# A change to a kernel

A Trainium2 kernel in raw Bass. Each change is traced through the code before it is run; then its result is given, and at the end why.

## The inputs

From the reference program:

~~~python
D_MODEL = 1024
BATCH = 1
SEQ = 512
DEPTH = 2
DEC_BATCH = 8
DEC_SEQ = 8
PAST_LEN = 256
PAGE_SIZE = 128
N_A = DEPTH // 2
N_B = DEPTH - N_A
CONV_W = 31
N_HEADS = 16
N_KV = 4
GROUP = N_HEADS // N_KV
HEAD_DIM = D_MODEL // N_HEADS
KV_W = N_KV * HEAD_DIM
Q_W = N_HEADS * HEAD_DIM
L_CMP = 32
STRIDE = 16
CMP_R = L_CMP // STRIDE
CMP_HID = 2 * HEAD_DIM
L_SEL = 64
TOP_N = 16
WINDOW = 512
Q_BLK = 128
D_FF = (8 * D_MODEL + 3 * 256 - 1) // (3 * 256) * 256
N_MOD = 6 * DEPTH + 4
EPS = 1e-6
FORCE = 1e3
NEG = -1e30
kernel_name = 'yoco_conformer_nsa_decoder_step'
~~~

The reference program's inputs, by name, type and shape:

~~~text
x_prompt: float32 [1, 512, 1024]
x_sample: float32 [8, 8, 1024]
cache_kv: float32 [20, 128, 4, 4, 64]
page_table: int32 [8, 2]
state_win: float32 [8, 256, 2, 4, 64]
state_conv: float32 [1, 8, 30, 1024]
c_prompt: float32 [1, 1024]
c_sample: float32 [8, 1024]
w_ada: float32 [1024, 16384]
b_ada: float32 [16384]
norm_g: float32 [2, 2, 1024]
conv_w_pw1: float32 [1, 1024, 2048]
conv_b_pw1: float32 [1, 2048]
conv_w_dw: float32 [1, 31, 1024]
conv_b_dw: float32 [1, 1024]
conv_ln_g: float32 [1, 1024]
conv_ln_b: float32 [1, 1024]
conv_w_pw2: float32 [1, 1024, 1024]
ffn_w_up: float32 [2, 1024, 5632]
ffn_w_down: float32 [2, 2816, 1024]
kv_norm_g: float32 [1024]
w_kv: float32 [1024, 1536]
w_cmp1: float32 [2, 32, 64, 128]
w_cmp2: float32 [2, 128, 64]
pe_cmp: float32 [2, 32, 64]
nsa_w_in: float32 [1, 1024, 1072]
nsa_w_o: float32 [1, 1024, 1024]
final_norm_g: float32 [1024]
~~~

## The kernel

This version passes the check below. Parts that the changes do not touch are left out, as marked.

~~~python
from contextlib import ExitStack
import concourse.bass as bass
from concourse import mybir
F32 = mybir.dt.float32
F32R = mybir.dt.float32r
I32 = mybir.dt.int32
ACT = mybir.ActivationFunctionType
ALU = mybir.AluOpType
AX = mybir.AxisListType
P = 128
D = 1024
DC = D // P
TP = 512
NB, NT = 8, 8
TS = NB * NT
T = TP + TS
HT = T // 2
CW = 31
# ... lines 19 to 34 left out
NORMS = [(R_NG, 0, 1), (R_NG + 8, 3, 4), (R_KVG, 12, 13), (R_NG + 16, 6, 7), (R_NG + 24, 9, 10), (R_FING, 14, 15)]
# ... lines 36 to 47 left out
    for hf in range(2):
# ... lines 49 to 64 left out
STEPS = (CW + 3) // 4
# ... lines 66 to 69 left out
STRIP = 512
N_STRIP = 16 * D // STRIP
STRIPS_FIRST = 4
# ... lines 73 to 80 left out
RING_ADA = 3
# ... lines 82 to 146 left out
def build(nc, a, o, c):
    ctx = ExitStack()
    with ctx:
        sems = {}
        def S(name):
            if name not in sems:
                sems[name] = ctx.enter_context(nc.semaphore(name))
            return sems[name]
        base = [(nc.sbuf_base + 31) // 32 * 32]
        def at(name, shape, off, dt=F32):
            return nc.alloc_sbuf_tensor_at(name, shape, dt, offset=off)
        def place(name, shape, dt=F32):
            n = 4
            for s in shape[1:]:
                n *= s
            off = base[0]
            base[0] += (n + 31) // 32 * 32
            return at(name, shape, off, dt)
# ... lines 165 to 206 left out
        mods = place("mods", [P, 16 * DC, 1 + NB])
        rA = region(RING_ADA * 4 * STRIP * 4)
        ada = at("ada", [P, RING_ADA, 4, STRIP], rA)
# ... lines 210 to 224 left out
        assert o3 + 1312 <= rA + RING_ADA * 4 * STRIP * 4
# ... lines 226 to 235 left out
        Cw = [at(f"Cw{i}", [P, 2, 512], off_) for i, off_ in enumerate((rW + 14336, rW + 22528, rT))]
        rR2 = region(T * 4)
        r = at("r", [P, T], rR2)
        oTs = at("oTs", [P, DC, TS], rR2)
# ... lines 240 to 248 stand in the diff
        stage = at("stage", [P, 2, D], rG)
        P2 = at("P2", [P, 8, 2 * NKV, TP // 16], rG)
        vc_s = at("vc_s", [NCS, NB, NKV, HD], rG)
        taps4 = at("taps4", [P, 2, 4, STEPS, 32], rG)
        ident = place("ident", [P, P])
        ones = place("ones", [P, P])
        vT = place("vT", [P, R_END])
        wdT = place("wdT", [P, CW * DC])
        rB = region(P * 4)
# ... lines 258 to 264 stand in the diff
        acoef = place("acoef", [P, DC, 1 + NB])
        epst = place("epst", [P, 1])
        scrap = place("scrap", [P, 1])
        distc = place("distc", [P, 4, NCP])
        maskc = place("maskc", [P, NCP])
        tmask = place("tmask", [P, NT])
        tabc = place("tabc", [P, NCS])
        rtmp = place("rtmp", [P, 2, TS])
        pgt = place("pgt", [1, NB * NPG], I32)
        qsc = place("qsc", [P, DC])
        slk = place("slk", [P, NH])
        nminS = place("nminS", [P, 2, 3])
        sumsS = place("sumsS", [P, 2, 3])
        wgtS = place("wgtS", [P, 2, 3])
        assert base[0] <= nc.sbuf_usable_end, (base[0], nc.sbuf_usable_end)
        ps = ctx.enter_context(nc.psum_tensor("ps", [P, 8, 512], F32))
# ... lines 281 to 285 left out
        def half(t_, h):
            return t_[:, h * HT:(h + 1) * HT]
        def statsh(h):
            return ps[:, 6 + h, 0:HT]
# ... lines 290 to 296 stand in the diff
        raw_in = [S(f"raw_in{i}") for i in range(RING)]
        hi_ready, lo_ready = S("hi_ready"), S("lo_ready")
        tile_done, tile_free = S("tile_done"), S("tile_free")
        ada_in = [S(f"ada_in{i}") for i in range(3)]
        ada_used, ada_row, ada_tr, ada_ev = S("ada_used"), S("ada_row"), S("ada_tr"), S("ada_ev")
# ... lines 302 to 307 left out
        def load_unit(sp, u, shift=0):
# ... lines 309 to 311 left out
            sp.dma_start(raw[:, slot, 0:K, 0:w], src[:, :, bass.ds(c0 + shift, w)]).then_inc(raw_in[slot], 16)
        def load_ada(sp, n):
            if n >= RING_ADA:
                sp.wait_ge(ada_used, n - RING_ADA + 1)
            c0, k0 = ORDER[n // 2] * STRIP, n % 2 * 4
            sp.dma_start(ada[:, n % RING_ADA], wada[:, k0:k0 + 4, c0:c0 + STRIP]).then_inc(ada_in[n % RING_ADA], 16)
        SPLIT_AHEAD = 3
        xi_rows = [P, P, P, P, TS, 120, 120]
# ... lines 320 to 330 left out
        CMP_PLAN = {0: [], 1: [], 2: [("bias", 0), ("turn", 0), ("turn", 1)], 3: [("turn", 2), ("turn", 3)],
# ... lines 332 to 339 left out
                mine = [b for b in range(NB) if TURN[("s_oturn", b, 0)] % 2 == par]
                if mine:
                    turned(eng, ("s_oturn", mine[-1], 0))
        block = ctx.enter_context(nc.Block())
# ... lines 344 to 350 stand in the diff
                while n_ada < min(n, 2 * N_STRIP):
                    load_ada(sp, n_ada)
                    n_ada += 1
            u_next = 0
            def unit():
                nonlocal u_next
                if u_next >= RING:
                    sp.wait_ge(lo_ready, u_next - RING + 1)
                load_unit(sp, u_next)
# ... lines 360 to 371 left out
            strips(2 * (STRIPS_FIRST + STRIPS_AHEAD) + RING_ADA)
# ... lines 373 to 378 left out
            def plain(to):
                nonlocal u_next
                while u_next < to:
                    sp.wait_ge(lo_ready, u_next - RING + 1)
                    load_unit(sp, u_next)
                    u_next += 1
            for layer in range(2):
                if layer:
                    plain(U_WO)
                    for b in range(NB):
                        if b < 2:
                            sp.wait_ge(tile_done, U_WO)
                        elif b == 2:
                            sp.wait_ge(S("gs_dve"), 2)
                            sp.wait_ge(S("pt_pe"), TURN[("p_gates", 0, 0)] + 1)
                        else:
                            sp.wait_ge(S("s_pv"), b - 2)
# ... lines 396 to 402 left out
                        sp.dma_start(Cw[b % 3][:], win_rows[b]).then_inc(S(f"s_in{b % 3}"), 16)
                    sp.wait_ge(S("s_pv"), NB)
                    plain(U_WO + RING)
                for hf in range(2):
                    u0 = U_FFN[layer] + hf * F_UNITS
                    plain(u0)
                    n = 2 * LOOP_PAIRS
                    with sp.Fori(0, LOOPS) as i:
                        for k in range(n):
                            sp.wait_ge(lo_ready, i * n + (u0 + k - RING + 1))
                            load_unit(sp, u0 + k, shift=i * (LOOP_PAIRS * P))
# ... lines 414 to 417 left out
        def _(pool):
# ... lines 419 to 434 left out
            nc.gpsimd.memset(cpad[:], 0.0).then_inc(S("const"), 1)
            nc.gpsimd.memset(u_p[:, :, 0:CW - 1], 0.0).then_inc(S("const"), 1)
            pool.dma_start(pgt[:], a["page_table"].rearrange("b n -> (b n)").unsqueeze(0)).then_inc(S("pg_in"), 16)
# ... lines 438 to 454 stand in the diff
                pool.dma_start(o["conv_sample"][0, :, CW - 1 - NT + t, :], stage[NB * t:NB * t + NB, 1, :]).then_inc(S("cr_out"), 16)
            pool.wait_ge(tile_done, U_PW2 + 1)
            pool.wait_ge(ada_ev, 16 * DC)
# ... lines 458 to 472 left out
            for b in range(NB):
                if b == 2:
                    for n in range(1 + NB):
                        pool.wait_ge(tile_done, U_FFN[0] + 6 * (n + 1))
                        if n == 0:
                            pool.dma_start(o["conv_sample"][0, :, 0:CW - 1 - NT, :],
                                           a["state_conv"][0, :, NT:CW - 1, :]).then_inc(S("thru"), 16)
# ... lines 480 to 498 left out
            for tb in range(5):
# ... lines 500 to 504 left out
                else:
                    pool.dma_start(kvs, stage[0:TS, 0, :]).then_inc(S("kv_out0"), 16)
# ... lines 507 to 515 left out
            for what, n, _x in ATT:
                if what == "weigh":
                    L = P * (KVI(n)[1] + 1)
                    pool.wait_ge(S("pw"), n + 1)
                    for s in (0, 2, 4, 6, 1, 3, 5, 7):
                        nc.gpsimd.tensor_tensor(Pp[:, n % 2, s, 0:L], Pp[:, n % 2, s, 0:L],
                                                wgt[:, n % 2, s:s + 1].to_broadcast([P, L]), ALU.mult).then_inc(S("scaled"), 1)
                elif what == "s_weigh":
                    pool.wait_ge(S("s_wgt"), n + 1)
                    for br in range(2):
                        nc.gpsimd.tensor_tensor(Ps[:, n % 2, br, :], Ps[:, n % 2, br, :],
                                                wgtS[:, n % 2, 1 + br:2 + br].to_broadcast([P, NKS]),
                                                ALU.mult).then_inc(S("s_scaled"), 1)
            for tb in range(5):
                n = P if tb < 4 else TS
# ... lines 531 to 539 left out
        def _(act):
            A = nc.scalar.activation
            def split_hi(u, ub=None):
                if u >= NU:
                    return
                K, w = UNITS[u][2], UNITS[u][4]
                if ub is None:
                    act.wait_ge(raw_in[u % RING], 16 * (u // RING + 1))
                    if u >= RING:
                        act.wait_ge(tile_done, u - RING + 1)
                else:
                    i, n = ub
                    act.wait_ge(raw_in[u % RING], i * (16 * n // RING) + 16 * (u // RING + 1))
                    act.wait_ge(tile_done, i * n + (u - RING + 1))
                A(wh[:, u % RING, 0:K, 0:w], raw[:, u % RING, 0:K, 0:w], ACT.Copy).then_inc(hi_ready, 1)
# ... lines 555 to 568 stand in the diff
                A(halves(r[:]), stats0, ACT.Sqrt, scale=1.0 / D, bias=epst[:]).then_inc(S("st_rms"), 1)
            def square(g, m):
                act.wait_ge(x_upd, DC * HALF_RES[g] + m + 1)
                if m >= 2:
# ... lines 573 to 581 left out
            def root_half(g, h):
                act.wait_ge(S("st_ck"), 2 * g + h + 1)
                A(half(r, h), statsh(h), ACT.Sqrt, scale=1.0 / D, bias=epst[:]).then_inc(S("st_rms"), 1)
            def hi_half(g, h, cc):
# ... lines 586 to 589 left out
                A(dst[:, cc, h * HT:h * HT + n], t2[:, cc % 2, h * HT:h * HT + n], ACT.Identity,
                  bias=mods[:, NORMS[k][1] * DC + cc, 0:1]).then_inc(S("n_hi"), 1)
            def end_stage(g):
# ... lines 593 to 598 left out
                split_hi(u + SPLIT_AHEAD)
# ... lines 600 to 610 left out
                if g == 3:
                    for tb in range(2):
                        act.wait_ge(S("f_pe"), tb + 1)
                        A(stage[:, tb].rearrange("p (b f) -> p b f", b=2), ps[:, 2 * tb:2 * tb + 2, :], ACT.Copy).then_inc(S("fe_act"), 1)
                else:
                    act.wait_ge(S("n_s"), 3 * g + 3)
                    A(Hh[:, :, TP:T], fs[:], ACT.Copy).then_inc(S("n_hi"), 1)
                for cc in range(DC):
                    hi_half(g, 1, cc)
            def norm3_hi():
                act.wait_ge(tile_done, U_IN)
                act.wait_ge(S("n3_s"), 3)
                A(Hh[:, :, TP:T], fs[:], ACT.Copy).then_inc(S("n3_hi"), 1)
                for cc in range(DC):
                    act.wait_ge(S("n3_t"), cc + 1)
                    A(Hh[:, cc, 0:TP], t2[:, cc % 2, 0:TP], ACT.Identity,
                      bias=mods[:, NORMS[3][1] * DC + cc, 0:1]).then_inc(S("n3_hi"), 1)
# ... lines 628 to 643 left out
            A(cpad[:, :, 0:1 + NB], ps[:, 6, 0:72].rearrange("p (b k) -> p k b", k=DC), ACT.Copy).then_inc(S("vec_act"), 1)
            def block_out(bk, at_=1):
                act.wait_ge(S("xi_pe"), bk + 1)
# ... lines 647 to 650 left out
                else:
                    dst = u_s[:, 4 * at_:4 * at_ + 4, 0:CW - 1, 4 * (bk - 5):4 * (bk - 4)].rearrange("p c t b -> p c b t")
                    src = src.rearrange("p c (b t) -> p c b t", b=4)
                A(dst, src, ACT.Copy).then_inc(S("xi_act"), 1)
# ... lines 655 to 658 left out
                block_out(bk)
            act.wait_ge(S("xi_dve"), 5)
            act.wait_ge(S("xi_act"), 5)
            square0(0, 4)
# ... lines 663 to 674 stand in the diff
                act.wait_ge(S("n0_s"), 3 * q + 3)
                A(Hh[:, 4 * q:4 * q + 4, TP:T], fs[:, 4 * q:4 * q + 4], ACT.Copy).then_inc(S("n0_hi"), 1)
            def norm0_hi(cc):
                act.wait_ge(S("n0_t"), cc + 1)
                A(Hh[:, cc, 0:TP], t2[:, cc % 2, 0:TP], ACT.Identity, bias=mods[:, cc, 0:1]).then_inc(S("n0_hi"), 1)
# ... lines 680 to 689 stand in the diff
                norm0_hi(cc)
            for h in range(2):
                block_out(5, h)
            def sample_rows(j):
                if j == 0:
                    act.wait_ge(S("wd4"), 2)
                    act.wait_ge(S("xi_act"), 9)
                act.wait_ge(tile_free, 2 * (j + 1))
                if j:
                    act.wait_ge(S("cs_pe"), j)
                for g in range(4):
                    for sh in range(4):
                        n = (CW - 1 + NT - sh) * NB
                        A(us4[32 * sh:32 * sh + 32, g, 0:n], u_s[32 * g:32 * g + 32, j, sh:, :].rearrange("p t b -> p (t b)"),
# ... lines 704 to 710 stand in the diff
                for k in range(2):
                    u = 2 * j + k
                    if STRIP_PLAN[u] > 1:
                        strip_out(s_, s_ - 1)
                        s_ += 1
                    if k == 1:
# ... lines 717 to 721 left out
                        A(halves(t2[:, j % 2, :]), tile(u), ACT.Sigmoid,
                          bias=vT[:, R_B1 + DC + j:R_B1 + DC + j + 1]).then_inc(S("sig"), 1)
                    if u == 1:
                        split_hi(3)
# ... lines 726 to 729 left out
                    if u:
                        split_hi(u + SPLIT_AHEAD)
# ... lines 732 to 745 left out
            A(stage[0:CW - 1, 0, :].rearrange("p (b f) -> p b f", b=2), ps[0:CW - 1, 0:2, :], ACT.Copy).then_inc(S("cr_ev"), 1)
            A(stage[0:TS, 1, :].rearrange("p (b f) -> p b f", b=2), ps[0:TS, 2:4, :], ACT.Copy).then_inc(S("cr_ev"), 1)
            act.wait_ge(S("ln_pe"), DC)
            A(halves(mu[:]), stats0, ACT.Copy, scale=1.0 / D).then_inc(S("ln_mu"), 1)
# ... lines 750 to 753 left out
            A(halves(r[:]), stats0, ACT.Sqrt, scale=1.0 / D, bias=epst[:]).then_inc(S("ln_rms"), 1)
            strip_out(s_, s_ - 1)
            s_ += 1
            for cc in range(DC):
                act.wait_ge(S("ln_t"), cc + 1)
                A(y[:, cc, :], t2[:, cc % 2, :], ACT.Silu, scale=vT[:, R_LNG + cc:R_LNG + cc + 1],
                  bias=vT[:, R_LNB + cc:R_LNB + cc + 1]).then_inc(S("ln_s"), 1)
                act.wait_ge(S("ln_s"), cc + 1)
                A(Hh[:, cc, :], y[:, cc, :], ACT.Copy).then_inc(S("ln_hi"), 1)
# ... lines 763 to 770 left out
            def ffn(layer):
                act.wait_ge(S("n_lo"), 17 * (1 if layer == 0 else 3))
                for hf in range(2):
                    u0 = U_FFN[layer] + hf * F_UNITS
                    q0 = (2 * layer + hf) * FHC
                    for p in range(FHC):
# ... lines 777 to 785 left out
                        A(ah[:, p, :], t, ACT.Copy).then_inc(S("ff_hi"), 1)
# ... lines 787 to 793 left out
            def cmp_turn(b):
# ... lines 795 to 797 left out
                A(CPv[:, :, b % 4].rearrange("p f h n -> p h n f"),
                  ps[:, 7, :].rearrange("p (h n f) -> p h n f", h=NKV, f=8), ACT.Copy).then_inc(S("cp_act"), 1)
            def cmp_hidden(g2):
                n = 4 * NKV * NCS
                for t in range(2):
# ... lines 803 to 806 left out
                    A(dst, ps[:, 6 + t, 0:n], ACT.Silu, bias=peb[:, t:t + 1]).then_inc(S("hc"), 1)
            def cmp_bias():
                act.wait_ge(S("hp_pe"), 1)
                A(peb[:], ps[:, 6, 0:2], ACT.Copy).then_inc(S("hc"), 1)
                act.wait_ge(S("hc"), 1)
            def cmp_prompt():
                for t in range(2):
                    act.wait_ge(S("hp_pe"), 2 + t)
                    A(t2[:, 0, P * t:P * t + G * NCP], ps[:, 6 + t, 0:G * NCP], ACT.Silu, bias=peb[:, t:t + 1]).then_inc(S("hc"), 1)
# ... lines 816 to 828 left out
            def rows_out(k):
# ... lines 830 to 838 left out
                A(dst, src, ACT.Copy).then_inc(S("rt_ev"), 1)
                if g3:
                    A(vrow[0:n, tb, g3 - 1].rearrange("p h d -> p (h d)"), src[:, 256:512], ACT.Copy).then_inc(S("rt_ev"), 1)
# ... lines 842 to 935 left out
        def _(dve):
            V = nc.vector
            def split_lo(u):
                if u >= NU:
                    return
                K, w = UNITS[u][2], UNITS[u][4]
                dve.wait_ge(hi_ready, u + 1)
                V.tensor_tensor(wl[:, u % RING, 0:K, 0:w], raw[:, u % RING, 0:K, 0:w],
                                wh[:, u % RING, 0:K, 0:w].bitcast(F32), ALU.subtract).then_inc(lo_ready, 1)
            def per_seq(ap):
                return ap.unsqueeze(3).to_broadcast([P, DC, NB, NT])
            def coefficients(k, n):
                g0, sh, sc = NORMS[k]
# ... lines 949 to 967 left out
            def residual_lo(g, m):
                gt = GATES[HALF_RES[g]] * DC + m
                dve.wait_ge(S("tile_half"), 2 * g + m - DC + 3)
                V.scalar_tensor_tensor(x[:, m, 0:HT], tile(end_unit(g) + m - DC + 2)[:, 0, :], mods[:, gt, 0:1],
                                       x[:, m, 0:HT], ALU.mult, ALU.add).then_inc(S("x_half"), 1)
            def residual_hi(g, m):
# ... lines 974 to 977 left out
                V.tensor_tensor(rtmp[:, m % 2, :].rearrange("p (b t) -> p b t", b=NB),
                                t[:, 1, HT - TS:HT].rearrange("p (b t) -> p b t", b=NB),
                                mods[:, gt, 1:].unsqueeze(2).to_broadcast([P, NB, NT]), ALU.mult).then_inc(S("r_s"), 1)
                V.scalar_tensor_tensor(x[:, m, HT:TP], t[:, 1, 0:TP - HT], mods[:, gt, 0:1], x[:, m, HT:TP],
                                       ALU.mult, ALU.add).then_inc(tile_free, 1)
                dve.wait_ge(S("r_s"), DC * rs + m + 1)
                V.tensor_tensor(x[:, m, TP:T], x[:, m, TP:T], rtmp[:, m % 2, :], ALU.add).then_inc(x_upd, 1)
            def end_stage(g):
                k, u = HALF_NORM[g], end_unit(g)
                sh = NORMS[k][1]
                def scaled(h, cc):
# ... lines 989 to 994 left out
                    V.scalar_tensor_tensor(t2[:, cc % 2, h * HT:h * HT + n], x[:, cc, h * HT:h * HT + n], acoef[:, cc, 0:1],
                                           r[:, h * HT:h * HT + n], ALU.mult, ALU.mult).then_inc(S("n_t"), 1)
                def low(h, cc):
                    n = HT if h == 0 else TP - HT
                    if k < 5:
                        dve.wait_ge(S("n_hi"), 17 * g + 9 * h + cc + 1)
                        V.scalar_tensor_tensor(Hl[:, cc, h * HT:h * HT + n], t2[:, cc % 2, h * HT:h * HT + n],
                                               mods[:, sh * DC + cc, 0:1], Hh[:, cc, h * HT:h * HT + n].bitcast(F32),
                                               ALU.add, ALU.subtract).then_inc(S("n_lo"), 1)
# ... lines 1004 to 1030 left out
                V.tensor_tensor(f4, x[:, :, TP:T].rearrange("p c (b t) -> p c b t", b=NB), per_seq(acoef[:, :, 1:]),
                                ALU.mult).then_inc(S("n_s"), 1)
# ... lines 1033 to 1035 left out
                V.tensor_tensor(f3, f3, r[:, TP:T].unsqueeze(1).to_broadcast([P, DC, TS]), ALU.mult).then_inc(S("n_s"), 1)
                dve.wait_ge(S("n_s"), 3 * g + 2)
                V.tensor_tensor(f4, f4, per_seq(mods[:, sh * DC:(sh + 1) * DC, 1:]), ALU.add).then_inc(S("n_s"), 1)
# ... lines 1039 to 1047 left out
            def norm3():
                sh = NORMS[3][1]
                coefficients(3, 5)
                f4 = fs[:].rearrange("p c (b t) -> p c b t", b=NB)
                V.tensor_tensor(f4, x[:, :, TP:T].rearrange("p c (b t) -> p c b t", b=NB), per_seq(acoef[:, :, 1:]),
                                ALU.mult).then_inc(S("n3_s"), 1)
                dve.wait_ge(S("n3_s"), 1)
                V.tensor_tensor(fs[:], fs[:], r[:, TP:T].unsqueeze(1).to_broadcast([P, DC, TS]), ALU.mult).then_inc(S("n3_s"), 1)
                dve.wait_ge(S("n3_s"), 2)
                V.tensor_tensor(f4, f4, per_seq(mods[:, sh * DC:(sh + 1) * DC, 1:]), ALU.add).then_inc(S("n3_s"), 1)
                def scaled(cc):
                    if cc >= 2:
                        dve.wait_ge(S("n3_lo"), cc)
                    V.scalar_tensor_tensor(t2[:, cc % 2, 0:TP], x[:, cc, 0:TP], acoef[:, cc, 0:1], r[:, 0:TP],
                                           ALU.mult, ALU.mult).then_inc(S("n3_t"), 1)
# ... lines 1063 to 1066 left out
                for cc in range(DC):
                    dve.wait_ge(S("n3_hi"), cc + 2)
                    V.scalar_tensor_tensor(Hl[:, cc, 0:TP], t2[:, cc % 2, 0:TP], mods[:, sh * DC + cc, 0:1],
                                           Hh[:, cc, 0:TP].bitcast(F32), ALU.add, ALU.subtract).then_inc(S("n3_lo"), 1)
                    if cc + 2 < DC:
                        scaled(cc + 2)
            def residual(rs, m, u):
# ... lines 1074 to 1077 left out
                V.tensor_tensor(rtmp[:, m % 2, :].rearrange("p (b t) -> p b t", b=NB),
                                t[:, 1, HT - TS:HT].rearrange("p (b t) -> p b t", b=NB),
                                mods[:, g, 1:].unsqueeze(2).to_broadcast([P, NB, NT]), ALU.mult).then_inc(S("r_s"), 1)
                V.scalar_tensor_tensor(x[:, m, 0:HT], t[:, 0, :], mods[:, g, 0:1], x[:, m, 0:HT],
                                       ALU.mult, ALU.add).then_inc(S("r_p"), 1)
                V.scalar_tensor_tensor(x[:, m, HT:TP], t[:, 1, 0:TP - HT], mods[:, g, 0:1], x[:, m, HT:TP],
                                       ALU.mult, ALU.add).then_inc(tile_free, 1)
                dve.wait_ge(S("r_s"), DC * rs + m + 1)
                V.tensor_tensor(x[:, m, TP:T], x[:, m, TP:T], rtmp[:, m % 2, :], ALU.add).then_inc(x_upd, 1)
            for bk in range(5):
                dve.wait_ge(S("xi_pe"), bk + 1)
                n = xi_rows[bk]
                V.tensor_copy(x[:, 0:4, bk * P:bk * P + n],
                              ps[:, 2 * ROW_BANK[bk], 0:4 * n].rearrange("p (c t) -> p c t", c=4)).then_inc(S("xi_dve"), 1)
            def add_squares(c0, c1):
                V.tensor_tensor(sqb[:, c0, :], sqb[:, c0, :], sqb[:, c1, :], ALU.add).then_inc(S("st_a0"), 1)
            for cc in (0, 4):
# ... lines 1095 to 1098 left out
                dve.wait_ge(S("st_a0"), 3 * (cc // 4) + 2)
                add_squares(cc, cc + 2)
                if cc == 0:
                    dve.wait_ge(S("vec_pe"), 1)
# ... lines 1103 to 1112 stand in the diff
            dve.wait_ge(S("st_r"), 1)
            def norm0(q):
                c4 = slice(4 * q, 4 * q + 4)
                dve.wait_ge(ada_ev, 8 * (q + 1))
                V.scalar_tensor_tensor(acoef[:, c4, :], mods[:, DC + 4 * q:DC + 4 * q + 4, :], 1.0,
                                       vT[:, R_NG + 4 * q:R_NG + 4 * q + 4].unsqueeze(2).to_broadcast([P, 4, 1 + NB]),
                                       ALU.add, ALU.mult).then_inc(S("n_a"), 1)
                dve.wait_ge(S("n_a"), q + 1)
                f4 = fs[:, c4, :].rearrange("p c (b t) -> p c b t", b=NB)
                def per_seq(ap):
                    return ap.unsqueeze(3).to_broadcast([P, 4, NB, NT])
                V.tensor_tensor(f4, x[:, c4, TP:T].rearrange("p c (b t) -> p c b t", b=NB), per_seq(acoef[:, c4, 1:]),
                                ALU.mult).then_inc(S("n0_s"), 1)
                dve.wait_ge(S("n0_s"), 3 * q + 1)
                V.tensor_tensor(fs[:, c4, :], fs[:, c4, :], r[:, TP:T].unsqueeze(1).to_broadcast([P, 4, TS]), ALU.mult).then_inc(S("n0_s"), 1)
                dve.wait_ge(S("n0_s"), 3 * q + 2)
                V.tensor_tensor(f4, f4, per_seq(mods[:, c4, 1:]), ALU.add).then_inc(S("n0_s"), 1)
                def scaled(cc):
                    if cc >= 2:
                        dve.wait_ge(S("n0_lo"), cc + (cc - 2) // 4)
                    V.scalar_tensor_tensor(t2[:, cc % 2, 0:TP], x[:, cc, 0:TP], acoef[:, cc, 0:1], r[:, 0:TP],
                                           ALU.mult, ALU.mult).then_inc(S("n0_t"), 1)
                def low(cc):
                    dve.wait_ge(S("n0_hi"), cc + q + 2)
                    V.scalar_tensor_tensor(Hl[:, cc, 0:TP], t2[:, cc % 2, 0:TP], mods[:, cc, 0:1],
                                           Hh[:, cc, 0:TP].bitcast(F32), ALU.add, ALU.subtract).then_inc(S("n0_lo"), 1)
                scaled(4 * q)
                scaled(4 * q + 1)
                dve.wait_ge(S("n0_hi"), 5 * q + 1)
                V.tensor_tensor(Hl[:, c4, TP:T], fs[:, c4, :], Hh[:, c4, TP:T].bitcast(F32), ALU.subtract).then_inc(S("n0_lo"), 1)
                for cc in range(4 * q, 4 * q + 4):
                    low(cc)
# ... lines 1145 to 1157 stand in the diff
            taps = S("conv")
            odd_sum = r[:, 0:TP]
            for j in range(DC):
                ua = 2 * j
                if j:
                    split_lo(ua + SPLIT_AHEAD)
                dve.wait_ge(S("sig"), j + 1)
                ta, sg, b1 = tile(ua), t2[:, j % 2, :], vT[:, R_B1 + j:R_B1 + j + 1]
                n0 = CW - 1
                V.scalar_tensor_tensor(u_p[:, j, n0:n0 + HT], ta[:, 0, :], b1, sg[:, 0:HT], ALU.add, ALU.mult).then_inc(S("glu_p"), 1)
                V.scalar_tensor_tensor(u_p[:, j, n0 + HT:n0 + TP], ta[:, 1, 0:TP - HT], b1, sg[:, HT:TP],
                                       ALU.add, ALU.mult).then_inc(S("glu_p"), 1)
# ... lines 1170 to 1175 stand in the diff
                n0 = (CW + 1) * j
                acc, wj = [y[:, j, 0:TP], odd_sum], [wdT[:, k * DC + j:k * DC + j + 1] for k in range(3)]
                V.tensor_scalar(acc[0], u_p[:, j, 0:TP], wj[0], vT[:, R_BDW + j:R_BDW + j + 1],
                                ALU.mult, ALU.add).then_inc(taps, 1)
# ... lines 1180 to 1183 left out
                V.tensor_scalar(acc[1], u_p[:, j, 1:1 + TP], wj[1], None, ALU.mult).then_inc(taps, 1)
                dve.wait_ge(taps, n0 + 1)
                V.scalar_tensor_tensor(acc[0], u_p[:, j, 2:2 + TP], wj[2], acc[0], ALU.mult, ALU.add).then_inc(taps, 1)
                if j == 0:
                    split_lo(ua + 1 + SPLIT_AHEAD)
                per = 4
                with dve.Fori(0, (CW - 3) // per) as i:
                    for k in range(3, 3 + per):
                        dve.wait_ge(taps, i * per + (n0 + k - 1))
                        V.scalar_tensor_tensor(acc[k % 2], u_p[:, j, bass.ds(i * per + k, TP)],
                                               wdT[:, bass.ds(i * (per * DC) + (k * DC + j), 1)], acc[k % 2],
# ... lines 1195 to 1200 stand in the diff
            for cc in range(DC):
                V.tensor_tensor(y[:, cc, :], y[:, cc, :], mu[:], ALU.subtract).then_inc(S("ln_yc"), 1)
            for cc in (4, 6):
                dve.wait_ge(S("ln_sq"), cc + 2)
                V.tensor_tensor(sqb[:, cc, :], sqb[:, cc, :], sqb[:, cc + 1, :], ALU.add).then_inc(S("ln_sq2"), 1)
# ... lines 1206 to 1209 left out
            def ln_t(cc):
                if cc >= 2:
                    dve.wait_ge(S("ln_s"), cc - 1)
                V.tensor_tensor(t2[:, cc % 2, :], y[:, cc, :], r[:], ALU.mult).then_inc(S("ln_t"), 1)
# ... lines 1214 to 1220 left out
            dve.wait_ge(ada_ev, 8 * 3)
            for m in range(DC - 2):
                residual(0, m, U_PW2 + m)
                split_lo(U_PW2 + m + SPLIT_AHEAD)
                add_square(0, m)
            def ffn(layer):
                for hf in range(2):
                    u0 = U_FFN[layer] + hf * F_UNITS
                    q0 = (2 * layer + hf) * FHC
                    for p in range(FHC):
                        q = q0 + p
                        split_lo(u0 + 2 * p + SPLIT_AHEAD)
# ... lines 1233 to 1235 left out
                        V.tensor_tensor(t, tile(u0 + 2 * p + 1), t, ALU.mult).then_inc(tile_free, 2)
# ... lines 1237 to 1239 left out
                    dve.wait_ge(x_upd, DC * (1 + 3 * layer + hf))
# ... lines 1241 to 1246 left out
            dve.wait_ge(ada_ev, 4 * N_STRIP)
# ... lines 1248 to 1294 left out
            for t in range(DC):
# ... lines 1296 to 1298 left out
                for par in range(2):
                    V.tensor_scalar(qs[64 * (kv % 2):64 * (kv % 2) + 64, kv // 2, :, 2 * (t % 2) + par, :],
                                    smp_cols(tile(u)[64 * par:64 * par + 64]), -SCALE, None,
                                    ALU.mult).then_inc(S("q_dve") if par == 0 else tile_free, 1)
# ... lines 1303 to 1323 left out
            def cmp_scores(n):
# ... lines 1325 to 1327 left out
                for par in range(2):
                    V.tensor_tensor(z[:, par::2], ps[:, 2 * (k % 2) + par, 0:2 * NCP].rearrange("p (g c) -> p g c", g=2),
                                    distc[:, i, :].unsqueeze(1).to_broadcast([P, 2, NCP]), ALU.add).then_inc(S("sc"), 1)
                dve.wait_ge(S("sc"), 2 * k + 2)
                V.tensor_reduce(nmin[:, n % 2, 8:12], z, AX.X, ALU.min).then_inc(S("zc"), 2)
                dve.wait_ge(S("zc"), 4 * n + 2)
                V.tensor_tensor(z, z, nmin[:, n % 2, 8:12].unsqueeze(2).to_broadcast([P, G, NCP]), ALU.subtract).then_inc(S("zc"), 1)
                dve.wait_ge(S("zc"), 4 * n + 3)
                V.tensor_tensor(z, z, slk[:, G * kv:G * kv + G].unsqueeze(2).to_broadcast([P, G, NCP]), ALU.mult).then_inc(S("zc"), 1)
            def weights(n):
# ... lines 1338 to 1349 left out
                if i == 0:
                    V.tensor_tensor(z, z, maskc[:].unsqueeze(1).to_broadcast([P, G, NCP]), ALU.mult).then_inc(S("zmask"), 1)
                    dve.wait_ge(S("zmask"), sum(KVI(k)[1] == 0 for k in range(n + 1)))
                dve.wait_ge(W, 4 * n + 3)
                V.tensor_tensor(z, z, wgt[:, n % 2, 8:12].unsqueeze(2).to_broadcast([P, G, NCP]), ALU.mult).then_inc(W, 1)
            def s_scores(b):
# ... lines 1356 to 1366 left out
                V.tensor_tensor(z, ps[:, bank, NKS:NKS + NCS], tabc[:], ALU.add).then_inc(S("s_z"), 1)
# ... lines 1368 to 1371 left out
                V.tensor_reduce(nm[:, 0:1], z, AX.X, ALU.min).then_inc(S("s_z"), 1)
            def s_weights(b):
# ... lines 1374 to 1378 left out
                V.tensor_tensor(wgtS[:, b % 2, 0:3], wgtS[:, b % 2, 0:3], gs[:, :, b], ALU.mult).then_inc(S("s_wgt"), 1)
                dve.wait_ge(S("s_wgt"), b + 1)
                z = Pcs[:, b % 2, 0:NCS]
                V.tensor_scalar(z, z, wgtS[:, b % 2, 0:1], None, ALU.mult).then_inc(S("s_pc"), 1)
            def evacuate(m):
# ... lines 1384 to 1392 left out
                elif what == "s_gates":
                    tm = t2[:, 1, 0:3 * TS].rearrange("p (f t) -> p f t", t=NT)
                    V.tensor_tensor(tm, src[:, 0:3 * TS].rearrange("p (f t) -> p f t", t=NT),
                                    tmask[:].unsqueeze(1).to_broadcast([P, 3 * NB, NT]), ALU.mult).then_inc(S("pt_dve"), 1)
                    dve.wait_ge(S("pt_dve"), j // 2 + 1)
                    V.reduce_sum(gs[:].rearrange("p a b -> p (a b)"), tm, AX.X).then_inc(S("gs_dve"), 2)
# ... lines 1399 to 1404 left out
                elif what == "s_turn":
# ... lines 1406 to 1410 left out
                    V.tensor_copy(PTs[0:TS, 3 * x_ + 2], src[0:TS, 256:384]).then_inc(S("pt_dve"), 1)
# ... lines 1412 to 1451 left out
            for m in range(DC - 2):
                residual(3, m, U_WO + m)
                split_lo(U_WO + m + SPLIT_AHEAD)
# ... lines 1455 to 1458 left out
            for tb in range(2, 5):
                n = P if tb < 4 else TS
# ... lines 1461 to 1464 left out
        def _(pe):
            M = nc.tensor.matmul
            def tr(out, in_):
                return nc.tensor.transpose(out, in_, ident[0:in_.shape[0], 0:in_.shape[0]])
            def dense(u, hi, lo, ready=None, tiles=1, midway=None, ahead=None):
                K, w = UNITS[u][2], UNITS[u][4]
                pe.wait_ge(lo_ready, u + tiles)
                if u + tiles > RING:
                    pe.wait_ge(tile_free, u + tiles - RING)
                for k in range(K):
# ... lines 1475 to 1480 left out
                    for v in range(u, u + tiles):
                        s = v % RING
                        for i, (wt, rt) in enumerate(((wh, hi), (wh, lo), (wl, hi))):
                            for h in range(2):
                                last = M(ps[0:w, 2 * s + h, 0:HT], wt[:, s, k, 0:w], rt[:, k, h * HT:(h + 1) * HT],
                                         start=(k == 0 and i == 0), stop=(k == K - 1 and i == 2))
                        if k == K - 1:
                            last.then_inc(tile_done, 1)
# ... lines 1489 to 1499 stand in the diff
                strip_half(s_, 1)
            convs = 0
            def turn_strip(s_):
                pe.wait_ge(ada_row, s_ + 1)
                if convs:
# ... lines 1505 to 1513 stand in the diff
                last.then_inc(done, 1)
            def stat_half(g, h):
                pe.wait_ge(S("st_addh"), 2 * g + h + 1)
                M(statsh(h), ones[:], half(mu, h), start=True, stop=False)
                pe.wait_ge(S("st_sqh"), 4 * g + 2 * h + 2)
                M(statsh(h), ones[:], half(t2[:, (DC - 1) % 2], h), start=False, stop=True).then_inc(S("st_ck"), 1)
            def block_of(u, k, h, hi, lo, K):
                s = u % RING
                for i, (wt, rt) in enumerate(((wh, hi), (wh, lo), (wl, hi))):
                    last = M(ps[:, 2 * s + h, 0:HT], wt[:, s, k, :], rt[:, k, h * HT:(h + 1) * HT],
                             start=(k == 0 and i == 0), stop=(k == K - 1 and i == 2))
                return last
            def last_pair(g, hi, lo):
                u0 = end_unit(g)
                K = UNITS[u0][2]
                for h in range(2):
                    for u in (u0, u0 + 1):
                        if h == 0:
                            pe.wait_ge(lo_ready, u + 1)
# ... lines 1533 to 1538 left out
            def first_three(g):
                u0 = end_unit(g) + 2
                pe.wait_ge(lo_ready, u0 + 2)
# ... lines 1542 to 1548 left out
                pe.wait_ge(lo_ready, u0 + 3)
# ... lines 1550 to 1556 left out
                        if k == DC - 1:
                            last.then_inc(tile_done, 1)
                for k in range(DC):
                    last = block_of(u0 + 2, k, 1, Hh, Hl, DC)
# ... lines 1561 to 1567 stand in the diff
                n = xi_rows[bk]
                pe.wait_ge(S(f"xi_in{ROW_BUF[bk]}"), 16)
                if ROW_BANK[bk] in ROW_BANK[:bk]:
                    before = max(k for k in range(bk) if ROW_BANK[k] == ROW_BANK[bk])
                    if before < 5:
                        pe.wait_ge(S("xi_dve"), before + 1)
                    pe.wait_ge(S("xi_act"), before + 1 if before < 5 else 2 * before - 3)
                for cc in range(DC):
                    last = tr(ps[:, 2 * ROW_BANK[bk] + cc // 4, (cc % 4) * n:(cc % 4 + 1) * n],
                              rows_in(bk)[:, cc * P:(cc + 1) * P])
                last.then_inc(S("xi_pe"), 1)
# ... lines 1579 to 1582 left out
            strip_half(0, 0)
            for bk in range(2, 5):
                block_in(bk)
            strip_half(0, 1)
            pe.wait_ge(S("vec_in"), 16 * 8)
            pe.wait_ge(S("wd_in"), 16 * 3)
            tr(ps[:, 7, 0:R_END], rows0[0:R_END, 0, :])
            tr(ps[:, 7, R_END:R_END + 124], rows0[0:124, 1, :])
            tr(ps[:, 7, R_END + 124:R_END + 248], rows0[0:124, 2, :])
            tr(ps[:, 7, 384:512], rows0[:, 3, :]).then_inc(S("vec_pe"), 1)
            strip_half(1, 0)
            strip_half(1, 1)
            pe.wait_ge(S("xi_dve"), 3)
            pe.wait_ge(S("xi_act"), 3)
            pe.wait_ge(S("st_a0"), 3)
            sum_chunk(sqb[:, 0, :], 0, S("st_c0"), DC - 3, bank=4)
            pe.wait_ge(S("vec_dve"), 3)
            turn_strip(0)
            pe.wait_ge(S("st_a0"), 6)
            sum_chunk(sqb[:, 4, :], 4, S("st_c0"), DC - 3, bank=4)
# ... lines 1603 to 1611 stand in the diff
            def normed0(cc):
# ... lines 1613 to 1618 stand in the diff
                elif k == 6:
                    strip_half(4, 0)
            s_ = STRIPS_FIRST + STRIPS_AHEAD
            def next_strip():
                nonlocal s_
                strip(s_)
                turn_strip(s_ - 1)
                s_ += 1
            def sample_conv(j):
                pe.wait_ge(S("taps_in"), j + 1)
# ... lines 1629 to 1635 stand in the diff
            strip_half(4, 1)
            block_in(6)
            pe.wait_ge(S("xi_act"), 9)
            for u in range(2, U_PW2):
                dense(u, Hh, Hl, midway=next_strip if STRIP_PLAN[u] > 1 else None)
                if u in CONV_AT:
                    pe.wait_ge(ada_ev, 4 * (s_ - 1))
# ... lines 1643 to 1646 left out
            pe.wait_ge(ada_ev, 4 * (s_ - 1))
# ... lines 1648 to 1651 left out
            for cc in range(DC):
                tr(ps[0:CW - 1, cc // 4, (cc % 4) * P:(cc % 4 + 1) * P], u_p[:, cc, TP:TP + CW - 1])
            for cc in range(DC):
                last = tr(ps[0:TS, 2 + cc // 4, (cc % 4) * P:(cc % 4 + 1) * P],
                          u_s[:, cc, CW - 1:, :].rearrange("p t b -> p (t b)"))
            last.then_inc(S("cr_pe"), 1)
            for cc in range(DC - 1):
                pe.wait_ge(S("cs_ev"), cc + 1)
                pe.wait_ge(S("conv"), (CW + 1) * (cc + 1))
                sum_chunk(y[:, cc, :], cc, S("ln_pe"), bank=4)
            next_strip()
            pe.wait_ge(ada_ev, 4 * (s_ - 1))
# ... lines 1664 to 1666 left out
            pe.wait_ge(S("conv"), (CW + 1) * DC)
# ... lines 1668 to 1735 left out
            def cmp_keys(g2):
                n = 4 * NKV * NCS
                pe.wait_ge(S("hc"), 2 + 2 * g2)
                M(ps[0:HD, 6, 0:n], w2t[:, 0, :], t2[:, 1, 0:n], start=True, stop=True).then_inc(S("kc_pe"), 1)
# ... lines 1740 to 1749 left out
            def cmp_prompt_out():
                pe.wait_ge(S("hc"), 7)
                M(ps[0:HD, 6, 0:G * NCP], w2t[:, 0, :], t2[:, 0, 0:G * NCP], start=True, stop=True).then_inc(S("kc_pe"), 1)
# ... lines 1753 to 1988 left out
def shape_constants():
# ... lines 1990 to 2011 left out
    sel = np.zeros((P, 1 + NB))
# ... lines 2013 to 2035 left out
~~~

## The check

Each version is built for the chip and then run in the instruction-level simulator with its race detector on. The run must end, and the outputs must be finite and agree with the reference within bounds. A version can fail by a data race, a semaphore race, a deadlock, NaN or inf, wrong values, a read of memory that it has not written, or a refusal by the build. The simulator fills memory that was never written with NaN and refuses most reads of bytes that still belong to an earlier tile. The race detector takes semaphore waits and drains, with what follows from them, as order. Queue order serves between TensorE's matmuls and transposes, except in the row-tile case below; on another engine it does not order a compute instruction's write after an earlier compute instruction's read, whatever the distance. It also counts as data races, when nothing orders them, two engines on one PSUM bank and 32-partition quadrant, reads included; two matmuls from different row tiles of one tiling mode into one bank and quadrant; and two Pool instructions in which different Q7 cores both read or both write the same 16 partitions, the cores being counted from each operand's start partition. A wait on an engine's compute instruction covers its earlier compute instructions. Most reads of SBUF or PSUM bytes last written under another tensor's name are refused, padding included.

## Change 1, to the kernel above

~~~diff
--- before.py
+++ after.py
@@ -240,9 +240,8 @@
         rMu = region(T * 4)
         mu = at("mu", [P, T], rMu)
         dist = at("dist", [P, TP], rMu)
-        adarow = at("adarow", [P, STRIP], rMu)
         rS = region(DC * TS * 4)
-        ada_rows = (adarow, at("adarow2", [P, STRIP], rS))
+        ada_rows = [at(f"adarow{i}", [P, 4, P], (rMu, rS)[i]) for i in range(2)]
         fs = at("fs", [P, DC, TS], rS)
         qs = at("qs", [P, 2, NB, G, NT], rS)
         rG = region(2 * D * 4)
@@ -258,7 +257,6 @@
         badaT = at("badaT", [P, P], rB)
         w2t = at("w2t", [P, 2, HD], rB)
         cpad = place("cpad", [P, DC, 32])
-        sel = place("sel", [P, 1 + NB])
         sel32 = place("sel32", [P, 32])
         wd4 = place("wd4", [P, 4, STEPS, DC])
         peb = place("peb", [P, 2])
@@ -290,7 +288,9 @@
         def end_unit(g):
             return [U_PW2, U_FFN[0] + F_UNITS + 2 * FHC, U_WO, U_FFN[1] + F_UNITS + 2 * FHC][g] + DC - 2
         def row_of(s_):
-            return ada_rows[s_ >= STRIPS_FIRST + 2]
+            return ada_rows[s_ >= STRIPS_FIRST + 2][:, s_ % 4, :]
+        def strip_bank(s_):
+            return ps[:, 6, s_ % 2 * P:s_ % 2 * P + P]
         def smp_cols(t_):
             return t_[:, 1, HT - TS:HT].rearrange("p (b t) -> p b t", b=NB)
         stats0 = ps[:, 4:6, 0:HT]
@@ -344,7 +344,6 @@
         @block.sync
         def _(sp):
             sp.dma_start(ident[:], c["ident"]).then_inc(S("id_in"), 16)
-            sp.dma_start(sel[:], c["sel"]).then_inc(S("id_in"), 16)
             n_ada = 0
             def strips(n):
                 nonlocal n_ada
@@ -438,17 +437,16 @@
             nc.gpsimd.memset(wd4[:], 0.0).then_inc(S("wd4"), 1)
             pool.wait_ge(S("wd4"), 1)
             nc.gpsimd.memset(us4[96:P, :, (CW - 4 + NT) * NB:], 0.0).then_inc(S("wd4"), 1)
+            pool.wait_ge(S("wd4"), 2)
+            pool.wait_ge(S("xi_pe"), 5)
+            pool.wait_ge(S("vec_dve"), 4 + 16)
+            pool.wait_ge(lo_ready, 2)
+            for j in range(2):
+                nc.gpsimd.tensor_tensor(taps4[:, j % 2], sel32[:].unsqueeze(1).unsqueeze(1).to_broadcast([P, 4, STEPS, 32]),
+                                        wd4[:, :, :, j:j + 1].to_broadcast([P, 4, STEPS, 32]), ALU.mult).then_inc(S("taps_in"), 1)
             pool.wait_ge(ada_used, 2 * STRIPS_FIRST - 1)
             for bk in range(5, 7):
                 load_rows(bk)
-            pool.wait_ge(S("xi_pe"), 5)
-            pool.wait_ge(S("wd4"), 2)
-            pool.wait_ge(S("vec_dve"), 4 + 16)
-            for j in range(DC):
-                if j >= 2:
-                    pool.wait_ge(S("cs_pe"), j - 1)
-                nc.gpsimd.tensor_tensor(taps4[:, j % 2], sel32[:].unsqueeze(1).unsqueeze(1).to_broadcast([P, 4, STEPS, 32]),
-                                        wd4[:, :, :, j:j + 1].to_broadcast([P, 4, STEPS, 32]), ALU.mult).then_inc(S("taps_in"), 1)
             pool.wait_ge(S("cr_ev"), 2)
             pool.dma_start(o["conv_prompt"][0, 0], stage[0:CW - 1, 0, :]).then_inc(S("cr_out"), 16)
             for t in range(NT):
@@ -555,14 +553,14 @@
             def strip_out(s_, turned):
                 if s_ is not None:
                     act.wait_ge(ada_used, 2 * s_ + 2)
-                    if s_:
-                        act.wait_ge(ada_tr, s_)
-                    A(row_of(s_)[:], ps[:, 6, :], ACT.Copy).then_inc(ada_row, 1)
+                    if s_ >= 4:
+                        act.wait_ge(ada_tr, s_ - 3)
+                    A(row_of(s_), strip_bank(s_), ACT.Copy).then_inc(ada_row, 1)
                 if turned is not None:
                     act.wait_ge(ada_tr, turned + 1)
                     for k in range(4):
                         q = 4 * ORDER[turned] + k
-                        A(mods[:, q, :], ps[:, 7, 16 * k:16 * k + 9], ACT.Identity, bias=badaT[:, q:q + 1]).then_inc(ada_ev, 1)
+                        A(mods[:, q, :], ps[:, 7, 32 * k:32 * k + 9], ACT.Identity, bias=badaT[:, q:q + 1]).then_inc(ada_ev, 1)
             def root0():
                 A(scrap[:], epst[:], ACT.Sqrt).then_inc(S("st_tb"), 1)
                 act.wait_ge(S("st_c0"), 2)
@@ -663,12 +661,12 @@
             strip_out(0, None)
             square0(4, DC)
             strip_out(1, None)
+            split_hi(0)
             act.wait_ge(S("vec_dve"), 3)
             strip_out(None, 0)
-            split_hi(0)
+            split_hi(1)
             root0()
             strip_out(None, 1)
-            split_hi(1)
             strip_out(2, None)
             strip_out(None, 2)
             def norm0_smp(q):
@@ -680,10 +678,10 @@
             norm0_smp(0)
             norm0_hi(0)
             norm0_hi(1)
+            norm0_hi(2)
             strip_out(3, None)
-            norm0_hi(2)
+            norm0_hi(3)
             strip_out(None, 3)
-            norm0_hi(3)
             split_hi(2)
             norm0_smp(1)
             for cc in range(4, DC):
@@ -704,7 +702,7 @@
                           ACT.Copy).then_inc(S("us4_in"), 1)
             def sample_out(j):
                 act.wait_ge(S("cs_pe"), j + 1)
-                A(y[:, j, TP:T].rearrange("p (b t) -> p t b", b=NB), ps[:, 7, TS:2 * TS].rearrange("p (t b) -> p t b", b=NB),
+                A(y[:, j, TP:T].rearrange("p (b t) -> p t b", b=NB), ps[:, 7, 2 * P:2 * P + TS].rearrange("p (t b) -> p t b", b=NB),
                   ACT.Identity, bias=vT[:, R_BDW + j:R_BDW + j + 1]).then_inc(S("cs_ev"), 1)
             s_ = STRIPS_FIRST
             for j in range(DC):
@@ -1103,10 +1101,18 @@
                     V.tensor_copy(vT[:], ps[:, 7, 0:R_END]).then_inc(S("vec_dve"), 1)
                     V.tensor_copy(wdT[:], ps[:, 7, R_END:R_END + 248]).then_inc(S("vec_dve"), 1)
                     V.tensor_copy(badaT[:], ps[:, 7, 384:512]).then_inc(S("vec_dve"), 1)
+            dve.wait_ge(S("vec_dve"), 3)
+            dve.wait_ge(S("wd4"), 1)
+            V.tensor_reduce(sel32[:], ident[:].rearrange("p (g c) -> p c g", c=32), AX.X, ALU.add).then_inc(S("vec_dve"), 1)
+            wd_k = wdT[:].rearrange("p (k c) -> p k c", c=DC)
+            for g in range(4):
+                for sh in range(4):
+                    V.tensor_copy(wd4[32 * sh:32 * sh + 32, g, 0:(CW - sh + 3) // 4, :],
+                                  wd_k[32 * g:32 * g + 32, sh:CW:4, :]).then_inc(S("vec_dve"), 1)
             split_lo(0)
+            split_lo(1)
             dve.wait_ge(S("st_rms"), 1)
             V.reciprocal(r[:], r[:]).then_inc(S("st_r"), 1)
-            split_lo(1)
             dve.wait_ge(S("xi_act"), 5)
             dve.wait_ge(S("xi_dve"), 5)
             dve.wait_ge(S("vec_dve"), 3)
@@ -1145,13 +1151,6 @@
                     if cc + 2 < 4 * q + 4:
                         scaled(cc + 2)
             norm0(0)
-            V.tensor_reduce(sel32[:], ident[:].rearrange("p (g c) -> p c g", c=32), AX.X, ALU.add).then_inc(S("vec_dve"), 1)
-            dve.wait_ge(S("wd4"), 1)
-            wd_k = wdT[:].rearrange("p (k c) -> p k c", c=DC)
-            for g in range(4):
-                for sh in range(4):
-                    V.tensor_copy(wd4[32 * sh:32 * sh + 32, g, 0:(CW - sh + 3) // 4, :],
-                                  wd_k[32 * g:32 * g + 32, sh:CW:4, :]).then_inc(S("vec_dve"), 1)
             norm0(1)
             split_lo(2)
             dve.wait_ge(S("const"), 4)
@@ -1170,6 +1169,10 @@
                 V.scalar_tensor_tensor(u_s[:, j, n0:, :].rearrange("p t b -> p b t"), ta[:, 1, TP - HT:HT].rearrange("p (b t) -> p b t", b=NB), b1,
                                        sg[:, TP:T].rearrange("p (b t) -> p b t", b=NB), ALU.add, ALU.mult).then_inc(tile_free, 2)
                 split_lo(ua + SPLIT_AHEAD if j == 0 else ua + 1 + SPLIT_AHEAD)
+                if j >= 3:
+                    dve.wait_ge(S("cs_pe"), j - 2)
+                    V.tensor_tensor(taps4[:, (j - 1) % 2], sel32[:].unsqueeze(1).unsqueeze(1).to_broadcast([P, 4, STEPS, 32]),
+                                    wd4[:, :, :, j - 1:j].to_broadcast([P, 4, STEPS, 32]), ALU.mult).then_inc(S("taps_in"), 1)
                 if j == 3:
                     dve.wait_ge(S("xi_pe"), 7)
                 dve.wait_ge(S("glu_p"), 2 * (j + 1))
@@ -1195,6 +1198,10 @@
                                                ALU.mult, ALU.add).then_inc(taps, 1)
                 dve.wait_ge(taps, n0 + CW)
                 V.tensor_tensor(acc[0], acc[0], acc[1], ALU.add).then_inc(taps, 1)
+                if j == DC - 2:
+                    dve.wait_ge(S("cs_pe"), DC - 2)
+                    V.tensor_tensor(taps4[:, (DC - 1) % 2], sel32[:].unsqueeze(1).unsqueeze(1).to_broadcast([P, 4, STEPS, 32]),
+                                    wd4[:, :, :, DC - 1:DC].to_broadcast([P, 4, STEPS, 32]), ALU.mult).then_inc(S("taps_in"), 1)
             dve.wait_ge(S("ln_mu"), 1)
             dve.wait_ge(S("cs_ev"), DC)
             dve.wait_ge(taps, (CW + 1) * DC)
@@ -1489,11 +1496,12 @@
             def strip_half(s_, hf):
                 n = 2 * s_ + hf
                 pe.wait_ge(ada_in[n % RING_ADA], 16 * (n // RING_ADA + 1))
-                if hf == 0 and s_:
-                    pe.wait_ge(ada_row, s_)
-                for g in range(4):
-                    last = M(ps[32 * g:32 * g + 32, 6, :], cpad[:, 4 * hf + g, :], ada[:, n % RING_ADA, g, :],
-                             start=(hf == 0), stop=(hf == 1))
+                if hf == 0 and s_ >= 2:
+                    pe.wait_ge(ada_row, s_ - 1)
+                for k in range(4):
+                    for g in range(4):
+                        last = M(strip_bank(s_)[32 * g:32 * g + 32], cpad[:, 4 * hf + k, :], ada[:, n % RING_ADA, k, g * P:g * P + P],
+                                 start=(hf == 0 and k == 0), stop=(hf == 1 and k == 3))
                 last.then_inc(ada_used, 1)
             def strip(s_):
                 strip_half(s_, 0)
@@ -1505,9 +1513,7 @@
                     pe.wait_ge(S("cs_ev"), convs)
                 if s_:
                     pe.wait_ge(ada_ev, 4 * s_)
-                for k in range(4):
-                    last = M(ps[:, 7, 16 * k:16 * k + 9], row_of(s_)[:, P * k:P * k + P], sel[:], start=True, stop=True)
-                last.then_inc(ada_tr, 1)
+                tr(ps[:, 7, 0:P], row_of(s_)).then_inc(ada_tr, 1)
             def sum_chunk(src, cc, done, n=DC, bank=6):
                 for h in range(2):
                     last = M(ps[:, bank + h, 0:HT], ones[:], src[:, h * HT:(h + 1) * HT], start=(cc == 0), stop=(cc == n - 1))
@@ -1561,7 +1567,7 @@
                 last.then_inc(tile_done, 1)
             def normed3(cc):
                 pe.wait_ge(S("n3_lo"), cc + 2)
-            pe.wait_ge(S("id_in"), 32)
+            pe.wait_ge(S("id_in"), 16)
             pe.wait_ge(S("c_silu"), 1)
             tr(ps[:, 6, 0:72], rows0[0:72, 4, :]).then_inc(S("c_pe"), 1)
             def block_in(bk):
@@ -1603,9 +1609,8 @@
             turn_strip(1)
             strip_half(2, 0)
             strip_half(2, 1)
+            turn_strip(2)
             strip_half(3, 0)
-            turn_strip(2)
-            strip_half(3, 1)
             pe.wait_ge(S("st_rms"), 1)
             pe.wait_ge(S("xi_dve"), 5)
             pe.wait_ge(S("xi_act"), 5)
@@ -1613,6 +1618,7 @@
                 pe.wait_ge(S("n0_lo"), cc + 2 + cc // 4)
             def first_strips(k):
                 if k == 1:
+                    strip_half(3, 1)
                     turn_strip(3)
                 elif k == 4:
                     block_in(5)
@@ -1629,7 +1635,7 @@
                 pe.wait_ge(S("us4_in"), 16 * (j + 1))
                 for i in range(STEPS):
                     for g in range(4):
-                        last = M(ps[32 * g:32 * g + 32, 7, TS:2 * TS], taps4[:, j % 2, g, i, :],
+                        last = M(ps[32 * g:32 * g + 32, 7, 2 * P:2 * P + TS], taps4[:, j % 2, g, i, :],
                                  us4[:, g, 4 * i * NB:(4 * i + NT) * NB], start=(i == 0), stop=(i == STEPS - 1))
                 last.then_inc(S("cs_pe"), 1)
             dense(0, Hh, Hl, normed0, tiles=2, ahead=first_strips)
~~~

### Trace

1. Hunks in order.
 - Buffers: `adarow` and `adarow2` (each [P, 512]) become two [P, 4, P] tensors at rMu and rS. `sel` and its load go. `row_of` picks sub-row s_%4, and `strip_bank` picks bank 6, columns s_%2*128.
 - Pool: taps4 j=0,1 move earlier behind `lo_ready` 2; j=2..7 leave Pool.
 - ACT: `strip_out` copies 128 columns, its ada_tr wait becomes s_-3, and mods reads stride 32. `split_hi` and `norm0_hi` calls are reordered. `sample_out` reads bank 7 at column 256.
 - DVE: sel32/wd4 work moves ahead of `split_lo(0)`, and `split_lo(1)` moves ahead of the reciprocal. taps4 2..7 are built in the GLU loop.
 - PE: `strip_half` runs 16 matmuls and waits ada_row s_-1. `turn_strip` becomes one transpose. `id_in` becomes 16. Strips 2 and 3 are reordered. `sample_conv` writes bank 7 at column 256.

2. Sizes. [P, 4, P] fp32 is 2048 bytes per partition, equal to the old [P, 512]. Dropping `sel` only frees space.

3. Strip arithmetic. For each g, output partitions 32g..32g+31 receive `cpad[:, 4*hf+k, :]` against `ada[..., k, g*P:g*P+P]`. Start is set at hf=0, k=0 and stop at hf=1, k=3, so there are 8 contractions. Old code used g as both K chunk and partition group and summed through `sel`; the new code makes g the 128-column block. Transposing gives out[p, 32g+b], and mods reads `32 * k:32 * k + 9`. The values agree. Operands are 32 stationary columns and 128 moving columns, and the transpose is 128×128; all are legal.

4. has_written bits. The start of strip 1 clears bits of all of bank 6 in each quadrant, strip 0 columns included. PE completes matmuls in program order, so strip 0's group has ended, and only bits, not data, are cleared. No sum is lost.

5. Can ACT read strip s_-1 while PE writes strip s_? Both column ranges (0..127 and 128..255) lie in bank 6, 512 bytes each within one 2 KiB bank. ACT's `strip_out(0, None)` waits `ada_used` 2, then reads `strip_bank(0)` on all four quadrants.
 - PE after `strip_half(0, 1)`: waits `vec_in` 128 and `wd_in` 48, runs four transposes to bank 7, then `strip_half(1, 0)`.
 - That half waits `ada_in[2]` 16 and then `if hf == 0 and s_ >= 2`, which is false for s_=1. Its matmuls write bank 6.
 - The next PE wait naming row 0 is `turn_strip(0)` at `ada_row` 1, after both halves of strip 1.
 - vec_in, wd_in and ada_in are DMA increments. Load n=2 is under RING_ADA=3 and waits for nothing from ada_row.
 Thus ACT's read of bank 6 and PE's write of bank 6 in the same quadrants have no order. The Trainium skill's PSUM page says any two engines in one bank and quadrant collide even at disjoint columns. The removed form `if hf == 0 and s_: pe.wait_ge(ada_row, s_)` gave PE that wait. This is a data race.

6. Strip 2. `strip_half(2, 0)` waits `ada_row` 1, but `turn_strip(1)` just before waits `ada_row` 2, so rows 0 and 1 are both copied. For strip 3, `turn_strip(2)` waits `ada_row` 3 first. The gap is therefore at strip 1 and at later pairs such as strip 4 half 0 before row 3 unless a turn intervenes: `turn_strip(3)` at k==1 precedes it. In `next_strip`, `strip(s_)` comes before `turn_strip(s_ - 1)`, so strip s_ waits only row s_-2 at its start, and the collision recurs there unless an unseen line orders it.

7. Bank 7. `turn_strip(0)` follows `vec_dve` 3, so DVE's reads there are over. Later turns wait `ada_ev` 4*s_. The transpose (0..127) and the convolution (256..319) are both PE writes, and the `cs_ev` wait before a turn remains.

8. sel32 and wd4. DVE reads ident under `vec_pe` 1, which follows PE's `id_in` wait. wdT follows `vec_dve` 3, and wd4 follows its memset. Pool waits `vec_dve` 20 = 3 + 1 + 16, and DVE delivers exactly that.

9. Deadlock through `lo_ready` 2? `split_hi(1)` sits behind `strip_out(None, 0)`, needing ada_tr 1, hence `turn_strip(0)`, hence `vec_dve` 3. DVE then issues both split_lo calls before waiting `st_rms`. Pool's later load of block 5 is needed only inside dense(0). No cycle.

10. taps4 in the DVE loop. j=3..7 build entries 2..6, each waiting `cs_pe` j-2. Entry 7 is built at the end of trip `j == DC - 2`, i.e. j=6, before trip 7 builds entry 6. Counts: Pool 2, then trips 3..6 give entries 2..5, total 6. The increment for entry 7 (slot 1) makes taps_in 7.
 - `sample_conv(6)` waits taps_in 7, met by entry 7's increment, while slot 0 still holds entry 4.
 - Trip 7 then writes slot 0 after only `cs_pe` 5. The printed us4_in wait of conv 6 needs tile_free 14, reached in trip 6.
 So PE's read of slot 0 and DVE's write are unordered on the printed lines; stale taps would also give wrong values. CONV_AT and nearby lines are left out, so the placement of that conv cannot be fixed.

11. The order of Pool's second taps_in increment against DVE's third rests on `cs_pe` 1, which needs only taps_in 1. Other chains run through omitted lines, so this stays open.

12. Ranking. Step 5 comes first: strip 1 is in the prologue, every line between is printed, and no wait gives the order. Step 10 is a second unordered access, much later. The forecast is a data race on PSUM bank 6 between ACT's copy of strip 0 and PE's matmuls of strip 1.

Verdict before the run: it fails with a data race (chance of passing: 4 in 100).

### Result

The version failed with a data race.

~~~text
PsumBankConflict: PSUM bank conflict (core 0): Activation READ(ps) and the earlier PE WRITE(ps) both use PSUM bank 6, partitions 0-31, and nothing orders them: the earlier instruction is PE instruction #82 and engine Activation is only synchronized with PE instructions through #73.
Prior Instruction I-7184 :  PE Matmult out=[dt.float32@ps_set+3200:[[4096, 32], [1, 128]]] in=[dt.float32@ada_79_set+4608:[[6144, 128], [1, 128]], dt.float32@cpad_125_set+32:[[256, 128], [1, 32]]] start_tensor_calc=False stop_tensor_calc=False tile_size=(128, 32) tile_position=(0, 0) 
Current Instruction I-1674 : ACT Activation wait:S[ada_used]>=2 out=[dt.float32@adarow0_111_set:[[512, 128], [1, 128]]] in=[dt.float32@ps_set+3072:[[4096, 128], [1, 128]], 0, 1, 0] func=ActivationFunctionType.Copy  update:S[ada_row]++1
~~~

## Trying a fix

Step 5: the PE write at `ps`+3200 is strip 1, the ACT read at +3072 is strip 0, both bank 6; ACT is ordered only through PE #73, not #82. `strip_half` must wait for row `s_`. Step 10's misordered taps, and step 11's open increment, need mending too.

~~~diff
--- before.py
+++ after.py
@@ -1170,8 +1170,9 @@
                                        sg[:, TP:T].rearrange("p (b t) -> p b t", b=NB), ALU.add, ALU.mult).then_inc(tile_free, 2)
                 split_lo(ua + SPLIT_AHEAD if j == 0 else ua + 1 + SPLIT_AHEAD)
-                if j >= 3:
-                    dve.wait_ge(S("cs_pe"), j - 2)
-                    V.tensor_tensor(taps4[:, (j - 1) % 2], sel32[:].unsqueeze(1).unsqueeze(1).to_broadcast([P, 4, STEPS, 32]),
-                                    wd4[:, :, :, j - 1:j].to_broadcast([P, 4, STEPS, 32]), ALU.mult).then_inc(S("taps_in"), 1)
+                if j >= 2:
+                    dve.wait_ge(S("taps_in"), j)
+                    dve.wait_ge(S("cs_pe"), j - 1)
+                    V.tensor_tensor(taps4[:, j % 2], sel32[:].unsqueeze(1).unsqueeze(1).to_broadcast([P, 4, STEPS, 32]),
+                                    wd4[:, :, :, j:j + 1].to_broadcast([P, 4, STEPS, 32]), ALU.mult).then_inc(S("taps_in"), 1)
                 if j == 3:
                     dve.wait_ge(S("xi_pe"), 7)
@@ -1199,8 +1200,4 @@
                 dve.wait_ge(taps, n0 + CW)
                 V.tensor_tensor(acc[0], acc[0], acc[1], ALU.add).then_inc(taps, 1)
-                if j == DC - 2:
-                    dve.wait_ge(S("cs_pe"), DC - 2)
-                    V.tensor_tensor(taps4[:, (DC - 1) % 2], sel32[:].unsqueeze(1).unsqueeze(1).to_broadcast([P, 4, STEPS, 32]),
-                                    wd4[:, :, :, DC - 1:DC].to_broadcast([P, 4, STEPS, 32]), ALU.mult).then_inc(S("taps_in"), 1)
             dve.wait_ge(S("ln_mu"), 1)
             dve.wait_ge(S("cs_ev"), DC)
@@ -1497,6 +1494,6 @@
                 n = 2 * s_ + hf
                 pe.wait_ge(ada_in[n % RING_ADA], 16 * (n // RING_ADA + 1))
-                if hf == 0 and s_ >= 2:
-                    pe.wait_ge(ada_row, s_ - 1)
+                if hf == 0 and s_:
+                    pe.wait_ge(ada_row, s_)
                 for k in range(4):
                     for g in range(4):
~~~

Each strip now starts after the previous row has left bank 6, and the turned rows keep their four buffers. DVE builds entry `j` in trip `j`, after `taps_in` reaches `j` and convolution `j - 2` has ended, so eight increments arrive in entry order. The new risk is a deadlock if the left-out lines place convolution `j - 2` unusually late; the tile ring likely leaves room. A further fault hidden in left-out lines is possible. Chance of passing: 77 in 100.

The patched version passed the check.

The pass confirms that the restored wait orders PE after ACT's copies in bank 6; the patched version was not run on a chip. `strip_half` must wait "for row `s_`" is loose enough to mislead: count `s_` covers row `s_ - 1`, and a bank that no other engine uses at that time would also do, though the printed lines do not show one to be free. It cures the fault and gives up the copy's overlap with the next strip. DVE builds entries 2 to 7; Pool keeps 0 and 1. No run tested the taps hunks alone.

## Why change 1 failed

The deciding rule is the Trainium skill's PSUM page: two engines on one bank and 32-partition quadrant conflict, even at disjoint columns. Before the change, `if hf == 0 and s_:` with `ada_row, s_` protected these lines.

A chip would be harmed when the two overlap: the page reports an error status and mostly wrong data for the reader.

The trace in hindsight. The forecast was right. Step 5 decided it and holds. Step 10's "after only `cs_pe` 5" is too weak, since DVE had already waited `cs_pe` 6 at the end of trip 6; that wait still does not cover conv 6, which raises `cs_pe` to 7.

Step 6's doubt about `next_strip` is not settled by the message; the patched version's `ada_row, s_` closes it for every strip. Step 10's second fault holds on the printed lines, though no run showed it: entry 7 raises `taps_in` to 7 before entry 6 exists, so conv 6's wait can be met early. The patched version builds entries in order.

Step 11's doubt is closed by DVE's wait for `taps_in` 2 before entry 2: DVE's first increment then comes after both of Pool's. Steps 10 and 11 rested partly on left-out lines, as they said.

To carry over. When a change packs two double-buffered results into one PSUM bank and loosens the wait between them, check every read and write by another engine by bank and 32-partition quadrant, not by column range.
